# A change to a kernel

A Trainium2 kernel in raw Bass. Each change is traced through the code before it is run; then its result is given, and at the end why.

## The inputs

From the reference program:

~~~python
D_MODEL = 1024
BATCH = 1
SEQ = 256
DEPTH = 1
A_HEADS = 8
A_HEAD_DIM = 64
A_WIDTH = A_HEADS * A_HEAD_DIM
MOBA_BLOCK = 256
MOBA_TOPK = 3
MOBA_Q_CHUNK = 32
B_HEADS = 8
B_NOPE = 64
B_ROPE = 32
B_V = 64
B_WIDTH = B_HEADS * B_V
Q_LORA = 256
KV_LORA = 128
MLA_Q_BLOCK = 128
PEER_HEADS = 8
PEER_NKEYS = 128
PEER_EXPERTS = PEER_NKEYS * PEER_NKEYS
PEER_HALF = 128
PEER_QDIM = 2 * PEER_HALF
PEER_TOPK = 16
PEER_TOKEN_CHUNK = 128
ROPE_THETA = 10000.0
RMS_EPS = 1e-6
IN_WIDTHS = (A_WIDTH, A_WIDTH, A_WIDTH, Q_LORA, KV_LORA, B_ROPE, D_MODEL, D_MODEL)
IN_TOTAL = 3 * A_WIDTH + Q_LORA + KV_LORA + B_ROPE + 2 * D_MODEL
DEPTH_2 = 2
PLE_DIM = 256
N_EVEN = (DEPTH_2 + 1) // 2
N_ODD = DEPTH_2 // 2
A_WIDTH_2 = D_MODEL // 2
A_GROUPS = 4
A_GROUP_DIM = A_WIDTH_2 // A_GROUPS
A_CHUNK = 128
B_HEADS_2 = 4
B_HEAD_DIM = (D_MODEL // 2) // B_HEADS_2
B_WIDTH_2 = B_HEADS_2 * B_HEAD_DIM
B_CONV = 4
B_CHUNK = 64
C_HEADS = 8
C_HEAD_DIM = D_MODEL // (2 * C_HEADS)
Q_BLOCK = 128
def setup_inputs(seed=0):
    out = dict(first_inputs(seed))
    for name, value in second_inputs(seed + 1).items():
        if name != "x":
            out[name + "_2"] = value
    return out
def setup_inputs(seed=0):
    import zlib
    import numpy as np
    out = dict(_drawn_inputs(seed))
    spreads = {}
    factors = {'mix_norm_g': 7.725,
     'q_norm_g': 8.0,
     'kv_norm_g': 8.0,
     'ffn_norm_g': 26.08,
     'gmlp_v_gain_2': 3.643,
     'gdn_a_log_2': 3.092,
     'attn_q_gain_2': 2.991,
     'attn_k_gain_2': 3.301,
     'diff_lambda_2': 5.582,
     'ln_ple_2': 5.002}
    for name, (base, spread) in spreads.items():
        noise = np.random.default_rng([zlib.crc32(name.encode()), seed]).standard_normal(out[name].shape)
        drawn = base * np.exp(spread * noise) if base else spread * noise
        out[name] = __import__('jax').numpy.asarray(drawn.astype(out[name].dtype))
    for name, factor in factors.items():
        out[name] = (out[name] * factor).astype(out[name].dtype)
    return out
~~~

## The kernel

This version passes the check below. Parts that the changes do not touch are left out, as marked.

~~~python
from contextlib import ExitStack
import math
import numpy as np
import concourse.bass as bass
from concourse import mybir
F32 = mybir.dt.float32
F32R = mybir.dt.float32r
BF16 = mybir.dt.bfloat16
FP16 = mybir.dt.float16
U32 = mybir.dt.uint32
I32 = mybir.dt.int32
ACT = mybir.ActivationFunctionType
ALU = mybir.AluOpType
AX_X = mybir.AxisListType.X
P = 128
SEQ, D = 256, 1024
NT = SEQ // P
KD = D // P
# ... lines 19 to 26 left out
PE_H, NKEYS, TOPK = 8, 128, 16
# ... lines 28 to 31 left out
GATE = 2.0 ** 15
# ... lines 33 to 36 left out
RING = 4
AHEAD = 3
# ... lines 39 to 43 left out
R_START, R_QUERY, R_LAST, R_EVEN, R_MLP, R_PLE, R_ODD = 0, 1, 2, 3, (4, 7), (5, 8), 6
# ... lines 45 to 55 left out
R_LAM = R_SG + 128
R_ALOG = R_LAM + 256
# ... lines 58 to 64 stand in the diff
    def rows(name, src, blocks, c0, width):
        first[name] = len(plan)
        plan.extend((src, "row", k, c0, width) for k in blocks)
    def cols(name, src, blocks):
        first[name] = len(plan)
# ... lines 70 to 88 left out
    for layer in range(2):
# ... lines 90 to 98 left out
        for f in range(D_FF // P + 1):
            if f < D_FF // P:
                plan.append((f"w_mlp1_{layer}", "col", f, 0, D))
            if f:
                plan.append((f"w_mlp2_{layer}", "row", f - 1, 0, D))
        rows(f"gate{layer}", f"w_gate_{layer}", range(KD), 0, D)
# ... lines 105 to 120 stand in the diff
LOOPS.update({FIRST[f"mlp{n}"] + MLP_SKIP: MLP_ROUNDS for n in range(2)})
SOLVE = [
# ... lines 123 to 174 left out
def program(nc, ins, out):
    ctx = ExitStack()
    with ctx:
        base = -(-nc.sbuf_base // 32) * 32
        def at(name, offset, shape, dtype=F32):
            return nc.alloc_sbuf_tensor_at(name, shape, dtype, offset=base + offset)
        sems = {}
        def sem(name):
            name = SHARED.get(name, (name, 0))[0]
            if name not in sems:
                sems[name] = ctx.enter_context(nc.semaphore(name))
            return sems[name]
        def upto(name, value):
            return value + SHARED.get(name, (name, 0))[1]
        KB = 1024
        BIG, HT, MISC = 48 * KB, 176 * KB, 192 * KB
        w_raw = at("w_raw", 0, [P, RING, 1024])
        w_hi = at("w_hi", 16 * KB, [P, RING, 1024], F32R)
        w_lo = at("w_lo", 32 * KB, [P, RING, 1024], F32R)
        hT = at("hT", HT, [P, 2, KD, SEQ], F32R)
        hT_hi, hT_lo = hT[:, 0], hT[:, 1]
        misc_at = [MISC]
        def small(name, shape, dtype=F32):
            size = (2 if dtype in (BF16, FP16) else 4) * int(np.prod(shape[1:]))
            t = at(name, misc_at[0], shape, dtype)
            misc_at[0] += -(-size // 32) * 32
            return t
        ident = small("ident", [P, P])
# ... lines 203 to 208 left out
        HOT2 = misc_at[0]
# ... lines 210 to 212 left out
        gH = small("gH", [P, SEQ, 2], FP16)
        HOT1 = misc_at[0]
# ... lines 215 to 222 stand in the diff
        masks = at("masks", GT_AT, [P, 6, P])
        ones = at("ones", HOT2 + 3 * KB + KB // 2, [P, P])
# ... lines 225 to 227 left out
        rstd = small("rstd", [P, 2])
# ... lines 229 to 240 left out
        gc = small("gc", [P, 8])
        egc = small("egc", [P, 8])
# ... lines 243 to 248 stand in the diff
        def big(name, kb, shape, dtype=F32):
            assert kb * KB + 4 * int(np.prod(shape[1:])) <= 128 * KB, name
            return at(name, BIG + int(kb * KB), shape, dtype)
        X = big("X", 120, [P, NT, D])
# ... lines 253 to 277 left out
        sums = big("sums", 119.625, [P, 16, 2])
# ... lines 279 to 285 stand in the diff
        tk_s2 = big("tk_s2", 104, [P, 256])
        tk_v = big("tk_v", 105, [P, NT, 16, TOPK])
        tk_i = big("tk_i", 107, [P, NT, 16, TOPK], U32)
        tk_if = big("tk_if", 109, [P, NT, 16, TOPK])
        tk_bv = big("tk_bv", 111, [P, NT, PE_H, TOPK])
        tk_bp = big("tk_bp", 112, [P, NT, PE_H, TOPK], U32)
        tk_pa = big("tk_pa", 113, [P, 2, NT, PE_H, TOPK], U32)
        tk_pf = big("tk_pf", 115, [P, 2, NT, PE_H, TOPK])
# ... lines 294 to 302 stand in the diff
        RD = big("RD", 93, [P, NT, P])
# ... lines 304 to 359 left out
        p_lo = big("p_lo", 45, [P, 2, SEQ], F32R)
# ... lines 361 to 367 stand in the diff
        norm_banks = [col[0], col[1], mb[0], mb[1]]
# ... lines 369 to 382 left out
        def have_rstd(eng, which, t=NT - 1):
            eng.wait_ge(sem("rstd"), NT * which + t + 1)
# ... lines 385 to 388 left out
        key_bits = acc[0][:, P + SEQ:P + SEQ + NKEYS // 2]
# ... lines 390 to 396 stand in the diff
        rope_ps = [col[1], mb[0]]
        head_r = col[0][:, 0:32]
# ... lines 399 to 425 left out
        def acc_full(eng, g, bank):
            if bank < 3:
                eng.wait_ge(sem("acc_full"), 3 * GROUPS.index(g) + bank + 1)
            else:
                used(eng, last_of[g])
        def used(eng, j, i=0):
            eng.wait_ge(sem(f"used{j % RING}"), upto(f"used{j % RING}", j // RING + i + 1))
        @block.sync
        def _(sp):
            sp.dma_start(X[:, 0, :], x_dram[:, 0, :]).then_inc(sem("x0_in"), 16)
            sp.dma_start(cols[:, :], ins["cols"]).then_inc(sem("cols_in"), 16)
            def load(j, src=None, i=0):
                s = j % RING
                use = j // RING + i
                if j >= RING:
                    sp.wait_ge(sem(f"hi{s}"), upto(f"hi{s}", use))
                    sp.wait_ge(sem(f"lo{s}"), upto(f"lo{s}", use))
# ... lines 443 to 446 left out
                sp.dma_start(dst, src_of(j) if src is None else src).then_inc(sem(f"raw{s}"), 16)
            j = 0
            while j < len(PLAN):
                if j == RING:
                    sp.dma_start(pos_i[:, :], ins["positions"]).then_inc(sem("pos_in"), 16)
                    sp.dma_start(rows_f[:, :], ins["freqs"].to_broadcast([P, N_FREQ])).then_inc(
                        sem("freq_in"), 16)
# ... lines 454 to 466 stand in the diff
                    sp.dma_start(rows[:, :], ins["rows"].to_broadcast([P, R_ALL])).then_inc(
# ... lines 468 to 479 left out
            for b in range(4):
                t, c = b // 2, slice((b % 2) * 512, (b % 2 + 1) * 512)
# ... lines 482 to 488 stand in the diff
            def hi_in(j, i=0):
                pe.wait_ge(sem(f"hi{j % RING}"), upto(f"hi{j % RING}", j // RING + i + 1))
            def lo_in(j, i=0):
                pe.wait_ge(sem(f"lo{j % RING}"), upto(f"lo{j % RING}", j // RING + i + 1))
# ... lines 493 to 495 left out
            def row_chunk(j, i, hi, lo, first, last, freed=None, second_half=None, order=range(NT),
                          bank_free=None, by_half=False, freed_at=lambda t, n: 2 * t + n + 1):
                s = j % RING
                chunk_in(j, i)
                turns = [(t, n) for t in order for n in range(2)]
                if by_half:
                    turns = [(t, n) for n in range(2) for t in order]
                for i, (t, n) in enumerate(turns):
                    if t and n == 0 and second_half:
                        second_half()
                    if bank_free:
                        bank_free(t, n)
                    a, b = splits_of(j)[n]
                    o = acc[2 * t + n][:, 0:b - a]
                    if first and freed:
                        pe.wait_ge(sem(freed), upto(freed, freed_at(t, n)))
                    mm(o, hi(t), w_hi[:, s, a:b], start=first, stop=False)
                    mm(o, hi(t), w_lo[:, s, a:b], start=False, stop=False)
                    m = mm(o, lo(t), w_hi[:, s, a:b], start=False, stop=last)
                    if last and i < 3:
                        m.then_inc(sem("acc_full"), 1)
                m.then_inc(sem(f"used{s}"), 1)
            def row_group(g, freed, hi=None, lo=None, blocks=None, norm=None, before=None,
                          stream=None, last_by_half=False, **chunk):
                j0 = FIRST[g]
                hi = hi or (lambda k: lambda t: hT_hi[:, k, t * P:(t + 1) * P])
                lo = lo or (lambda k: lambda t: hT_lo[:, k, t * P:(t + 1) * P])
# ... lines 523 to 533 left out
            def col_chunk(j, i, bank, norm=None, hi=hT_hi, lo=hT_lo):
                s = j % RING
                chunk_in(j, i)
                wh = w_hi[:, s, :].rearrange("p (k n) -> p k n", k=KD)
                wl = w_lo[:, s, :].rearrange("p (k n) -> p k n", k=KD)
# ... lines 539 to 560 left out
                pe.wait_ge(sem("hT"), KD * norm + k + 1)
# ... lines 562 to 569 left out
            pe.wait_ge(sem("ident"), 2)
# ... lines 571 to 726 left out
            for n in range(16):
# ... lines 728 to 736 left out
                col_chunk(FIRST["query"] + n, 0, n % 2, norm=T_QUERY if n == 0 else None,
                          hi=hq_hi, lo=hq_lo)
                if n in (5, 8, 12):
                    key_scores((5, 8, 12).index(n))
            def u_chunk(q, r):
                n = r * 4 + q
                if not (isinstance(n, int) and n < 2):
                    pe.wait_ge(sem("u_sum"), n - 1)
                slot = (U0 + q) % RING
# ... lines 746 to 758 stand in the diff
                pe.wait_ge(sem("hot"), s + 1)
                if s >= 2:
                    pe.wait_ge(sem("gated"), s - 1)
                for t in range(QUAD):
                    o = mb[s % 2][:, t * P:(t + 1) * P]
# ... lines 764 to 780 stand in the diff
                    pe.wait_ge(sem("qp"), 15)
# ... lines 782 to 797 left out
            for s in range(0, STEPS, 2):
# ... lines 799 to 801 left out
                u_chunk((s + 1) % 4, (HALF + s + 1) // 4)
            v_round(0, first=True)
# ... lines 804 to 809 stand in the diff
            pe.wait_ge(sem("r_diag"), 1)
# ... lines 811 to 849 left out
            def uv_half(k, t):
                j, rows_ = FIRST["uv"] + k, slice(t * P, (t + 1) * P)
# ... lines 852 to 1170 left out
        def _(act):
            f = nc.scalar.activation
            counts = {}
            def then(ins, name):
                counts[name] = counts.get(name, 0) + 1
                ins.then_inc(sem(name), 1)
                act.wait_ge(sem(name), upto(name, counts[name]))
# ... lines 1178 to 1201 left out
                      ACT.Copy, scale=gain_of(turn, k)).then_inc(sem("hT_hi"), 1)
# ... lines 1203 to 1272 left out
            for u in range(A_H + B_H):
# ... lines 1274 to 1278 left out
                f(Pr[:, u % 2, P:3 * P], Sm[:, u % 2, P:3 * P], ACT.Exp, bias=mx[:, u, 1:2],
                  scale=-1.0, accum_out=sums[:, u, 1:2]).then_inc(sem("exp"), 1)
# ... lines 1281 to 1312 left out
            def key_scores(b):
                for t in range(NT):
                    act.wait_ge(sem("scT"), 2 * b + t + 1)
                    f(SC[:, t, 4 * b:4 * b + 4, :].rearrange("p a n -> p (a n)"), mb[t][:, :],
                      ACT.Copy, scale=rstd[:, t:t + 1]).then_inc(sem("sc"), 1)
            for n in range(16):
                if n == 3:
                    for k in range(KD):
                        if k % 2 == 0:
                            act.wait_ge(sem("fullT"), k + 2)
                        f(hT_hi[:, k, :], block_of(T_EXPERTS, k), ACT.Copy).then_inc(
                            sem("hT_hi"), 1)
# ... lines 1325 to 1328 left out
                f(QPT[:, n, :], col[n % 2][:, 0:SEQ], ACT.Copy).then_inc(sem("qp"), 1)
            def u_chunk(q, r):
# ... lines 1331 to 1336 stand in the diff
                tok = slice(QUAD * s, QUAD * s + QUAD)
                gate = mb[s % 2][:, :].rearrange("p (t c) -> p c t", t=QUAD)
                f(act_e[:, known:NKEYS, tok], gate[:, known:NKEYS, :], ACT.Copy).then_inc(
                    sem("gate_kept"), 1)
            def gelu_gated(s):
                n, known = HALF + s, QUAD * (s + 1)
                act.wait_ge(sem("u_sum"), n + 1)
# ... lines 1344 to 1351 stand in the diff
                if q == 1:
# ... lines 1353 to 1357 left out
            for n in range(LOOPED - 4, HALF):
                if n == FILLED_AT - 4:
# ... lines 1360 to 1367 stand in the diff
                split(U0 + HALF + s + AHEAD)
# ... lines 1369 to 1375 stand in the diff
            split(U0 + HALF + STEPS - 1 + AHEAD)
            gelu_gated(STEPS - 1)
            def gated_hi(r, q):
                c = 4 * r + q % 4 if q < 4 else 4 * (r + 1) + q % 4
# ... lines 1380 to 1386 stand in the diff
                    if q < count:
# ... lines 1388 to 1396 stand in the diff
            row_squares("ev_v", (1,))
            split_to(FIRST["zba"] + 7)
# ... lines 1399 to 1407 left out
            for t in range(NT):
                acc_full(act, "zba", 2 * t + 1)
                f(stat[:, 8 * t:8 * t + 8], acc[2 * t + 1][:, 0:8], ACT.Copy,
                  scale=r12[:, t:t + 1]).then_inc(sem("ba"), 1)
            act.wait_ge(sem("sp"), upto("sp", 1))
# ... lines 1413 to 1417 left out
            for t in range(NT):
                acc_full(act, "zba", 2 * t)
                f(Z[:, t, :], acc[2 * t][:, :], ACT.Silu, scale=r12[:, t:t + 1]).then_inc(
# ... lines 1421 to 1425 left out
            act.wait_ge(sem("sp"), upto("sp", 2))
# ... lines 1427 to 1448 left out
            def times_egc(dst, src, ready, name):
                act.wait_ge(sem(ready), upto(ready, 1))
                for t in range(NT):
                    for h in range(G_H):
                        x = f(dst[:, t, h, :], src[:, t, h, :], ACT.Copy,
                              scale=egc[:, 4 * t + h:4 * t + h + 1])
# ... lines 1455 to 1628 left out
        def _(pool):
            g = nc.gpsimd
            counts = {}
            def then(ins, name):
                counts[name] = counts.get(name, 0) + 1
                ins.then_inc(sem(name), 1)
                pool.wait_ge(sem(name), upto(name, counts[name]))
# ... lines 1636 to 1648 left out
            def rest(j, i=0):
                s = j % RING
                pool.wait_ge(sem(f"hi{s}"), upto(f"hi{s}", j // RING + 1 + i))
                if j >= RING:
                    used(pool, j - RING, i)
                w = PLAN[j][4]
                g.tensor_tensor(w_lo[:, s, 0:w], w_raw[:, s, 0:w], w_hi[:, s, 0:w].bitcast(F32),
                                ALU.subtract).then_inc(sem(f"lo{s}"), 1)
            def block_masks():
                pool.wait_ge(sem("gate"), STEPS)
                used(pool, V0 + 1)
                causal_mask(causal1, NEG)
                for c, base in ((0, 0), (1, P), (2, 0)):
                    g.iota(dist[:, c * P:(c + 1) * P], [[-1, P]], base=base, channel_multiplier=1,
                           allow_small_or_imprecise_dtypes=True).then_inc(sem("iota"), 1)
                then(g.memset(ones[:, :], 1.0), "ones")
                def within(m, size):
                    v = masks[:, m, :].rearrange("p (b f) -> p b f", f=size)
                    then(g.memset(masks[:, m, :], 1.0), "masks")
                    then(g.affine_select(out=v, in_=v, compare_op=ALU.is_ge, fill=0.0, base=0,
                                         pattern=[[-size, P // size], [0, size]],
                                         channel_multiplier=1), "masks")
                    then(g.affine_select(out=v, in_=v, compare_op=ALU.is_ge, fill=0.0,
                                         base=size - 1, pattern=[[size, P // size], [0, size]],
                                         channel_multiplier=-1), "masks")
                def triangle(m, base, step, mult):
                    v = masks[:, m, :]
                    then(g.affine_select(out=v, in_=v, compare_op=ALU.is_ge, fill=0.0, base=base,
                                         pattern=[[step, P]], channel_multiplier=mult), "masks")
                for m, size in ((0, 16), (1, 64), (2, 64), (3, 16), (5, 32)):
                    within(m, size)
                triangle(0, -1, -1, 1)
                triangle(1, -1, 1, -1)
                triangle(2, 0, 1, -1)
                then(g.tensor_tensor(masks[:, 4, :], masks[:, 5, :], masks[:, 3, :], ALU.subtract),
                     "masks")
                then(g.tensor_tensor(masks[:, 5, :], ones[:, :], masks[:, 5, :], ALU.subtract),
                     "masks")
                pool.wait_ge(sem("wst_in"), 16)
                g.affine_select(out=WST[:, :, :], in_=WST[:, :, :], compare_op=ALU.is_ge, fill=0.0,
                                base=0, pattern=[[0, M_G], [1, P]], channel_multiplier=-1).then_inc(
                    sem("wst"), 1)
            then(g.memset(minus_half[:, :], -0.5), "half")
            norms = [0]
            def row_rstd():
                for t in range(NT):
# ... lines 1695 to 1698 left out
                    g.tensor_tensor(rstd[:, r], ms[:, r], minus_half[:, r], ALU.pow).then_inc(
                        sem("rstd"), 1)
# ... lines 1701 to 1757 left out
            def delta_and_gmlp_maps():
# ... lines 1759 to 1769 left out
                for t in range(NT):
                    for m in range(M_G):
                        i = 4 * t + m
                        x = UV[:, t, 512 + m * P:512 + (m + 1) * P]
                        last = g.tensor_scalar(x, x, gsum[:, i:i + 1], gvar[:, i:i + 1], ALU.add,
# ... lines 1775 to 1778 left out
                                ALU.mult).then_inc(sem("gv"), 1)
                pool.wait_ge(sem("dec"), 4)
# ... lines 1781 to 1786 stand in the diff
                if j in norm_at:
                    row_rstd()
                if j == FIRST["zba"] + 3:
                    have_rstd(pool, R_LAST)
                    g.tensor_scalar(r12, rstd[:, :], 1.0, None, ALU.mult).then_inc(sem("r1_kept"), 1)
                if j == FIRST["zba"] + 5:
# ... lines 1793 to 1795 left out
                    g.tensor_tensor(r12, r12, rstd[:, :], ALU.mult).then_inc(sem("r12"), 1)
                for layer in range(2):
                    if j == FIRST[f"gate{layer}"]:
                        row_rstd()
                        have_rstd(pool, R_MLP[layer])
# ... lines 1801 to 1807 stand in the diff
                    with pool.Fori(0, LOOPS[j]) as i:
# ... lines 1809 to 1842 left out
        def _(dve):
            v = nc.vector
            counts = {}
            def then(ins, name="dve"):
                counts[name] = counts.get(name, 0) + 1
                ins.then_inc(sem(name), 1)
                dve.wait_ge(sem(name), upto(name, counts[name]))
# ... lines 1850 to 1852 left out
            def over(ap, shape, axis):
                return ap.unsqueeze(axis).to_broadcast(shape)
# ... lines 1855 to 1864 left out
                        dve.wait_ge(sem("hT_hi"), KD * turn + k + 2)
# ... lines 1866 to 1869 left out
                        op0=ALU.mult, op1=ALU.subtract).then_inc(sem("hT"), 1)
# ... lines 1871 to 1896 left out
            def residual(g, old=X, unscale=1.0):
                for t, n, a in banks(g):
                    c = slice(n * 512, (n + 1) * 512)
                    if g.startswith("mlp"):
                        x = v.scalar_tensor_tensor(out=X[:, t, c], in0=a[:, :], scalar=rsq[:, t:t + 1],
                                                   in1=old[:, t, c], op0=ALU.mult, op1=ALU.add)
                    elif unscale != 1.0:
                        x = v.scalar_tensor_tensor(out=X[:, t, c], in0=a[:, :], scalar=unscale,
                                                   in1=old[:, t, c], op0=ALU.mult, op1=ALU.add)
                    else:
                        x = v.tensor_tensor(X[:, t, c], a[:, :], old[:, t, c], ALU.add)
                    x.then_inc(sem("ev_" + g), 1)
# ... lines 1909 to 2035 left out
            gated = {}
# ... lines 2037 to 2075 left out
            for k in range(KD):
                if k % 2 == 0:
                    dve.wait_ge(sem("hT_hi"), KD * T_EXPERTS + k + 2)
                v.tensor_tensor(hT_lo[:, k, :], block_of(T_EXPERTS, k),
                                hT_hi[:, k, :].bitcast(F32), ALU.subtract).then_inc(sem("hT"), 1)
            summed = [0]
            def both_halves():
                n = summed[0]
# ... lines 2084 to 2090 stand in the diff
            def room(columns):
                cost = columns + 230
# ... lines 2093 to 2108 left out
            dve.wait_ge(sem("ev_wout"), upto("ev_wout", 4))
            dve.wait_ge(sem("iota"), 1)
            dve.wait_ge(sem("hT"), KD * (T_EXPERTS + 1))
# ... lines 2112 to 2122 left out
            first = first_ps.rearrange("p (t h a) -> p t h a", t=NT, h=PE_H)
# ... lines 2124 to 2177 left out
            then(v.reciprocal(stat[:, 16:32], stat[:, 16:32]))
            dve.wait_ge(sem("dve"), picked)
# ... lines 2180 to 2185 stand in the diff
            then(v.tensor_scalar(gH[:, :, :], twice(mb[0][:, 0:SEQ]), GATE, None, ALU.mult))
            then(v.scalar_tensor_tensor(out=gL[:, :, :], in0=twice(mb[0][:, 0:SEQ]), scalar=GATE,
# ... lines 2188 to 2216 left out
            def apply_gates(s):
                dve.wait_ge(sem("gate"), s + 1)
                known = HALF + s
# ... lines 2220 to 2222 left out
                dve.wait_ge(sem("gelu"), known)
                e = act_e[:, 0:known, tok]
                v.tensor_tensor(e, gate[:, 0:known, :], e, ALU.mult).then_inc(sem("gated"), 1)
            def merge(s):
                dve.wait_ge(sem("gelu"), HALF + s + 1)
                dve.wait_ge(sem("gate_kept"), s + 1)
                dve.wait_ge(sem("gated"), s + 1)
# ... lines 2230 to 2238 stand in the diff
            gate_hots(0)
            both_halves()
            first_hot(1)
            second_hot(1)
# ... lines 2243 to 2249 stand in the diff
                if s + 2 < STEPS:
# ... lines 2251 to 2253 left out
                if s:
# ... lines 2255 to 2262 stand in the diff
                s = j % RING
                dve.wait_ge(sem(f"hi{s}"), upto(f"hi{s}", j // RING + 1 + i))
# ... lines 2265 to 2280 stand in the diff
            for t in range(NT):
                have_rstd(dve, R_LAST, t)
# ... lines 2283 to 2297 left out
            then(v.tensor_tensor(sp_e, sp_e, sp_x, ALU.min), "sp")
            def softplus():
                dve.wait_ge(sem("sp_exp"), upto("sp_exp", 1))
                then(v.tensor_scalar(sp_u, sp_e, 1.0, None, ALU.add), "sp")
# ... lines 2302 to 2532 left out
            dve.wait_ge(sem("hT"), KD * (T_ODD + 1))
# ... lines 2534 to 2640 left out
def kernel(**inputs):
# ... lines 2642 to 2658 left out
    arrays = {
# ... lines 2660 to 2673 left out
        "w_out": a["w_out"][0],
        "w_query": col_form(a["w_peer_query"][0]),
# ... lines 2676 to 2681 stand in the diff
        "w_out_e": a["w_out_e_2"][0],
        "w_qkv_o": a["w_qkv_o_2"][0],
# ... lines 2684 to 2694 left out
    ins = {k: nc.dram_tensor(f"in_{k}", x.shape, mybir.dt.from_np(x.dtype),
# ... lines 2696 to 2700 left out
~~~

## The check

Each version is built for the chip and then run in the instruction-level simulator with its race detector on. The run must end, and the outputs must be finite and agree with the reference within bounds. A version can fail by a data race, a semaphore race, a deadlock, NaN or inf, wrong values, a read of memory that it has not written, or a refusal by the build. The simulator fills memory that was never written with NaN and refuses most reads of bytes that still belong to an earlier tile.

## Change 1, to the kernel above

~~~diff
--- before.py
+++ after.py
@@ -58,7 +58,12 @@
 R_DT = R_ALOG + 4
 R_ALL = R_DT + 4
 N_FREQ = A_DH // 2 + B_ROPE // 2
-ROWS_OVER = -(-R_ALL // SEQ)
+SPARSE = 32
+DENSE = SEQ - SPARSE
+PARTS = P // SPARSE
+SLOTS = PE_H * TOPK // PARTS
+PACK = 2 * SLOTS + 1
+ROWS_OVER = -(-R_ALL // DENSE)
 OUT_ORDER = [(n, b) for b in range(4) for n in range(2)]
 def chunk_plan():
     plan, first = [], {}
@@ -105,16 +110,22 @@
         rows(f"ple{layer}", f"w_ple_{layer}", range(PLE // P), 0, D)
     return plan, first
 PLAN, FIRST = chunk_plan()
-GROUPS = ["qk", "vc", "ga", "qup", "kvup", "br_a", "br_b", "wout", "v", "zba", "uv", "out_e",
+GROUPS = ["qk", "vc", "ga", "qup", "kvup", "br_a", "br_b", "wout", "zba", "uv", "out_e",
           "mlp0", "gate0", "ple0", "q1", "k1", "mlp1", "gate1", "ple1"]
 U0, V0 = FIRST["u"], FIRST["v"]
-HALF = NKEYS // 2
 LOW_BESIDE = {u: FIRST["gb"] + k for k, u in enumerate((2, 3, 5, 6, 8, 9, 11, 13, 15), 1)}
 QUAD = 4
-BETWEEN = 2180
+BETWEEN = 1910
+STEPS = DENSE // QUAD
+HALF = NKEYS - STEPS
 FILLED_AT = HALF - 4
-STEPS = SEQ // QUAD
 LOOPED = HALF - 4
+DOT_AT = [4 + 60 * j // SLOTS for j in range(SLOTS)]
+WEIGHTS_AT = 68
+ROW_AT = [70 + 54 * j // SLOTS for j in range(SLOTS)]
+TILES_AT = DOT_AT + ROW_AT
+SPARSE_GELU = 17
+POOL_LO = 3
 MLP_SKIP = 3
 MLP_ROUNDS = (D_FF // P - 2) // 2
 LOOPS = {U0: NKEYS // 4, V0: NKEYS // 4}
@@ -215,8 +226,7 @@
         hot1_hi = small("hot1_hi", [P, 2, 4, NKEYS], FP16)
         hot1_lo = small("hot1_lo", [P, 2, 4, NKEYS], FP16)
         key_row = small("key_row", [P, NKEYS], FP16)
-        W0_hi = at("W0_hi", HOT2, [P, 2, SEQ], F32R)
-        W0_lo = at("W0_lo", HOT1, [P, 2, SEQ], F32R)
+        W0 = at("W0", HOT2, [P, 2, 2, DENSE], F32R)
         causal = at("causal", GT_AT, [P, 3 * P])
         causal1 = at("causal1", HOT2 + 2 * KB, [P, 3 * P])
         WST = at("WST", HOT2, [P, M_G, P])
@@ -243,6 +253,10 @@
         gl = small("gl", [P, 16])
         mx1 = small("mx1", [P, 16, 2])
         sum1 = small("sum1", [P, 16, 2])
+        sparse_in = small("sparse_in", [P, PACK])
+        sparse_dot = small("sparse_dot", [P, SLOTS])
+        sparse_w = small("sparse_w", [P, SLOTS])
+        fold = small("fold", [P, SPARSE])
         assert base + misc_at[0] <= nc.sbuf_usable_end, misc_at[0]
         r12 = sum1[:, 0, :]
         rsq = sum1[:, 1, :]
@@ -279,7 +293,7 @@
         M = big("M", 0, [P, NT, D])
         cT_hi = big("cT_hi", 98, [P, 3, SEQ], F32R)
         cT_lo = big("cT_lo", 101, [P, 3, SEQ], F32R)
-        act_e = big("act_e", 0, [P, NKEYS, SEQ])
+        act_e = big("act_e", 0, [P, NKEYS, DENSE])
         QPT = big("QPT", 64, [P, 16, SEQ])
         KST = big("KST", 80, [P, 16, NKEYS])
         SC = big("SC", 88, [P, NT, 16, NKEYS])
@@ -294,9 +308,13 @@
         tk_c = big("tk_c", 117, [P, 256])
         tk_sel = big("tk_sel", 118, [P, 2, NT, PE_H, TOPK])
         tk_e = big("tk_e", 96, [P, PE_H, TOPK, TOPK])
-        W_hi = at("W_hi", HT, [P, 4, SEQ], F32R)
-        W_lo = at("W_lo", HT + 12 * KB, [P, 4, SEQ], F32R)
-        XB = at("XB", HT + 4 * KB, [P, NT, D])
+        W = at("W", HT, [P, 4, 2, DENSE], F32R)
+        expert_rows = [at(f"expert_rows{i}", HT + (8 + 4 * i) * KB, [P, D]) for i in range(2)]
+        sparse_pack = big("sparse_pack", 112, [P, PARTS, PACK])
+        sparse_h = big("sparse_h", 112, [P, D])
+        sparse_sum = big("sparse_sum", 116, [P, D])
+        outT = big("outT", 65, [P, 8, DENSE])
+        outT_lo = big("outT_lo", 73, [P, 8, DENSE])
         rows = big("rows", 0, [P, R_ALL])
         hq_hi = big("hq_hi", 0, [P, KD, SEQ], F32R)
         hq_lo = big("hq_lo", 8, [P, KD, SEQ], F32R)
@@ -361,7 +379,6 @@
         G2 = big("G2", 81, [P, NT, D])
         x_dram = ins["x"].rearrange("(t p) d -> p t d", p=P)
         out_dram = out.rearrange("(t p) d -> p t d", p=P)
-        x_spill = nc.dram_tensor("x_spill", [P, NT * D], F32).ap()
         acc = [ctx.enter_context(nc.psum_tensor(f"acc{i}", [P, 512], F32)) for i in range(4)]
         col = [ctx.enter_context(nc.psum_tensor(f"col{i}", [P, 512], F32)) for i in range(2)]
         mb = [ctx.enter_context(nc.psum_tensor(f"mb{i}", [P, 512], F32)) for i in range(2)]
@@ -390,7 +407,9 @@
         gH_bits, gL_bits = first_ps, acc[1][:, 0:SEQ]
         key_ps, gH_ps, gL_ps = pairs_of(key_bits), pairs_of(gH_bits), pairs_of(gL_bits)
         gelu_ps = [acc[2], acc[3]]
-        sum_ps = [acc[2][:, SEQ:2 * SEQ], acc[3][:, SEQ:2 * SEQ]]
+        sum_ps = [acc[2][:, SEQ:SEQ + DENSE], acc[3][:, SEQ:SEQ + DENSE]]
+        v_bank = acc + col + mb
+        both_of = lambda bank: bank[:, 0:2 * DENSE].rearrange("p (a s) -> p a s", a=2)
         ba = stat[:, 0:16].rearrange("p (t n) -> p t n", t=NT)
         inv1 = stat[:, 8:40].rearrange("p (w t) -> p w t", t=NT)
         turns_ps = col[0][:, 0:4 * N_FREQ].rearrange("p (t a f) -> p t a f", t=NT, a=2)
@@ -454,13 +473,8 @@
                 if j == FIRST["query"] + 5:
                     sp.wait_ge(sem("ev_wout"), upto("ev_wout", 4))
                     sp.dma_start(KST[:, :, :], ins["sub_keys"]).then_inc(sem("keys_in"), 16)
-                if j == FIRST["query"] + 8:
-                    sp.wait_ge(sem("ev_wout"), upto("ev_wout", 4))
-                    sp.dma_start(x_spill, X[:, :, :]).then_inc(sem("x_spilled"), 16)
                 if j == FIRST["zba"]:
                     used(sp, V0 + 1)
-                    sp.wait_ge(sem("x_spilled"), 16)
-                    sp.dma_start(XB[:, :, :], x_spill).then_inc(sem("x_back"), 16)
                     sp.wait_ge(sem("gate"), STEPS)
                     sp.dma_start(WST[:, :, :], ins["gmlp_w"]).then_inc(sem("wst_in"), 16)
                     sp.wait_ge(sem("W_lo"), ROWS_OVER)
@@ -482,7 +496,6 @@
                 sp.wait_ge(sem("x_ple1"), upto("x_ple1", b + 1))
                 sp.dma_start(out_dram[:, t, c], X[:, t, c]).then_inc(sem("stored"), 16)
             sp.wait_ge(sem("stored"), 64)
-            sp.wait_ge(sem("x_spilled"), 16)
         @block.tensor
         def _(pe):
             mm = nc.tensor.matmul
@@ -746,13 +759,13 @@
                 hi_in(U0 + q, r)
                 wh = w_hi[:, slot, :].rearrange("p (k n) -> p k n", k=KD)
                 wl = w_lo[:, slot, :].rearrange("p (k n) -> p k n", k=KD)
-                both = col[q % 2][:, :].rearrange("p (a s) -> p a s", a=2)
+                both = both_of(col[q % 2])
                 for k in range(KD):
-                    mm(both, wh[:, k, :], hT[:, :, k, :], start=k == 0, stop=k == KD - 1,
+                    mm(both, wh[:, k, :], hT[:, :, k, 0:DENSE], start=k == 0, stop=k == KD - 1,
                        skip_group_check=True)
                 lo_in(U0 + q, r)
                 for k in range(KD):
-                    m = mm(both[:, 0, :], wl[:, k, :], hT_hi[:, k, :], start=False,
+                    m = mm(both[:, 0, :], wl[:, k, :], hT_hi[:, k, 0:DENSE], start=False,
                            stop=k == KD - 1, skip_group_check=True)
                 m.then_inc(sem(f"used{slot}"), 1)
             def gates(s):
@@ -764,17 +777,65 @@
                     mm(o, hot2[:, s % 2, t, :], hot1_hi[:, s % 2, t, :], start=True, stop=False)
                     m = mm(o, hot2[:, s % 2, t, :], hot1_lo[:, s % 2, t, :], start=False, stop=True)
                 m.then_inc(sem("gate"), 1)
+            def bank_ready(b):
+                if b in (6, 7):
+                    pe.wait_ge(sem("gated"), STEPS)
+                elif b in (4, 5):
+                    pe.wait_ge(sem("u_sum"), NKEYS - 5 + b)
+                elif b in (2, 3):
+                    pe.wait_ge(sem("u_gated"), STEPS - 3 + b)
+            def v_chunk(q, r, first=False, last=False):
+                n = r * 4 + q
+                opening, closing = first and q == 0, last and q == 3
+                slot = (V0 + q) % RING
+                gated = W0[:, q, :, :] if first and q < 2 else W[:, q, :, :]
+                pe.wait_ge(sem("W_hi"), n + 1)
+                pe.wait_ge(sem("W_lo"), n + 1)
+                hi_in(V0 + q, r)
+                if closing:
+                    lo_in(V0 + q, r)
+                def wide(b):
+                    mm(both_of(v_bank[b]), w_hi[:, slot, b * P:(b + 1) * P], gated, start=opening,
+                       stop=closing, skip_group_check=True)
+                def narrow(b):
+                    return mm(v_bank[b][:, 0:DENSE], w_lo[:, slot, b * P:(b + 1) * P], gated[:, 0, :],
+                              start=False, stop=closing, skip_group_check=True)
+                if closing:
+                    for b in range(8):
+                        wide(b)
+                        m = narrow(b)
+                        if b < 7:
+                            m.then_inc(sem("v_full"), 1)
+                else:
+                    for b in (6, 7, 4, 0, 1, 2, 5, 3) if opening else range(8):
+                        if opening:
+                            bank_ready(b)
+                        wide(b)
+                    lo_in(V0 + q, r)
+                    for b in range(8):
+                        m = narrow(b)
+                m.then_inc(sem(f"used{slot}"), 1)
             def v_round(r, first=False, last=False):
                 for q in range(4):
-                    n = r * 4 + q
-                    hi, lo = (W0_hi, W0_lo) if first and q < 2 else (W_hi, W_lo)
-                    pe.wait_ge(sem("W_hi"), n + 1)
-                    pe.wait_ge(sem("W_lo"), n + 1)
-                    row_chunk(V0 + q, r, lambda t: hi[:, q, t * P:(t + 1) * P],
-                              lambda t: lo[:, q, t * P:(t + 1) * P],
-                              first and q == 0, last and q == 3,
-                              second_half=(lambda: pe.wait_ge(sem("u_gated"), STEPS))
-                              if first and q == 0 else None)
+                    v_chunk(q, r, first, last)
+            def expert_sums():
+                def turn_out(t, n):
+                    wide_ = P if t == 0 else P - SPARSE
+                    for b in range(4):
+                        m = pe.transpose(acc[2 * t + n][0:wide_, b * P:(b + 1) * P],
+                                         outT[:, 4 * n + b, t * P:t * P + wide_], ident[:, :])
+                    return m
+                pe.wait_ge(sem("out_sum"), 4)
+                turn_out(0, 0).then_inc(sem("outX"), 1)
+                pe.wait_ge(sem("fold"), 1)
+                pe.wait_ge(sem("tile_used"), 2 * SLOTS)
+                for n in range(2):
+                    mm(acc[2 + n][P - SPARSE:P, :], fold[:, :], sparse_sum[:, n * 512:(n + 1) * 512],
+                       start=True, stop=True, skip_group_check=True)
+                pe.wait_ge(sem("out_sum"), 8)
+                turn_out(0, 1).then_inc(sem("outX"), 1)
+                turn_out(1, 0).then_inc(sem("outX"), 1)
+                turn_out(1, 1).then_inc(sem("outX"), 1)
             block_in(T_EXPERTS, KD - 1)
             for q in range(4):
                 if q == 0:
@@ -804,6 +865,7 @@
             with pe.Fori(1, NKEYS // 4 - 1) as r:
                 v_round(r)
             v_round(NKEYS // 4 - 1, last=True)
+            expert_sums()
             raw_T(T_EVEN, "ev_v")
             row_group("zba", "ev_v", norm=T_EVEN)
             pe.wait_ge(sem("ones"), 1)
@@ -1331,6 +1393,19 @@
                 split(U0 + q + AHEAD, r)
                 act.wait_ge(sem("u_sum"), r * 4 + q + 1)
                 f(act_e[:, r * 4 + q, :], sum_ps[q % 2], ACT.Gelu).then_inc(sem("gelu"), 1)
+            def sparse_inputs():
+                act.wait_ge(sem("packed"), 1)
+                for g in range(PARTS):
+                    nc.scalar.dma_start(sparse_in[g * SPARSE:(g + 1) * SPARSE, :],
+                                        sparse_pack[P - SPARSE:P, g, :]).then_inc(
+                        sem("sparse_in"), 16)
+            def sparse_tokens():
+                act.wait_ge(sem("sparse_in"), 16 * PARTS)
+                for g in range(PARTS):
+                    nc.scalar.dma_start(sparse_h[g * SPARSE:(g + 1) * SPARSE, :],
+                                        X[P - SPARSE:P, 1, :]).then_inc(sem("sparse_h"), 16)
+                nc.scalar.dma_start(sparse_sum[:, :], ins["ffn_row"].to_broadcast([P, D])).then_inc(
+                    sem("sparse_h"), 16)
             def keep_gates(s):
                 act.wait_ge(sem("gate"), s + 1)
                 known = HALF + s
@@ -1344,8 +1419,8 @@
                 if s >= 2:
                     act.wait_ge(sem("u_gated"), s - 1)
                 x = f(gelu_ps[s % 2][:, 0:known], sum_ps[s % 2][:, 0:known], ACT.Gelu)
-                if known < SEQ:
-                    x = f(act_e[:, n, known:SEQ], sum_ps[s % 2][:, known:SEQ], ACT.Gelu)
+                if known < DENSE:
+                    x = f(act_e[:, n, known:DENSE], sum_ps[s % 2][:, known:DENSE], ACT.Gelu)
                 x.then_inc(sem("gelu"), 1)
             assert done[0] == U0 + AHEAD
             for q in range(4):
@@ -1360,8 +1435,11 @@
                     act.wait_ge(sem("best"), upto("best", 1))
                     f(tk_bv[:, :, :, :], tk_bv[:, :, :, :], ACT.Exp).then_inc(sem("best_exp"), 1)
                 u_chunk(n % 4, n // 4)
-            act.wait_ge(sem("x_spilled"), 16)
             for s in range(STEPS - 1):
+                if s == 2:
+                    sparse_inputs()
+                if s == 6:
+                    sparse_tokens()
                 keep_gates(s)
                 if s:
                     gelu_gated(s - 1)
@@ -1369,7 +1447,7 @@
             keep_gates(STEPS - 1)
             gelu_gated(STEPS - 2)
             def first_hi(q):
-                f(W0_hi[:, q, :], act_e[:, q, :], ACT.Copy).then_inc(sem("W_hi"), 1)
+                f(W0[:, q, 0, :], act_e[:, q, :], ACT.Copy).then_inc(sem("W_hi"), 1)
             act.wait_ge(sem("gated"), STEPS)
             first_hi(0)
             first_hi(1)
@@ -1380,7 +1458,7 @@
                 q, n = q % 4, r if q < 4 else r + 1
                 if not (isinstance(c, int) and c < 4):
                     used(act, V0 + q, n - 1)
-                f(W_hi[:, q, :], act_e[:, c, :], ACT.Copy).then_inc(sem("W_hi"), 1)
+                f(W[:, q, 0, :], act_e[:, c, :], ACT.Copy).then_inc(sem("W_hi"), 1)
             def v_round(r, count=4):
                 for q in range(4):
                     split(V0 + q + AHEAD, r)
@@ -1388,9 +1466,21 @@
                         gated_hi(r, q + 2)
             act.wait_ge(sem("u_gated"), STEPS)
             v_round(0)
-            with act.Fori(1, NKEYS // 4 - 1) as r:
+            with act.Fori(1, SPARSE_GELU) as r:
+                v_round(r)
+            act.wait_ge(sem("tile_used"), SLOTS)
+            f(sparse_w[:, :], sparse_dot[:, :], ACT.Gelu,
+              scale=sparse_in[:, 2 * SLOTS:PACK]).then_inc(sem("sparse_act"), 1)
+            with act.Fori(SPARSE_GELU, NKEYS // 4 - 1) as r:
                 v_round(r)
             v_round(NKEYS // 4 - 1, count=2)
+            for b in range(8):
+                if b < 7:
+                    act.wait_ge(sem("v_full"), b + 1)
+                else:
+                    used(act, V0 + NKEYS - 1)
+                f(outT_lo[:, b, :], v_bank[b][:, DENSE:2 * DENSE], ACT.Copy).then_inc(
+                    sem("out_lo"), 1)
             done[0] = FIRST["zba"] + AHEAD
             row_squares("ev_v", (0,))
             turned(T_EVEN)
@@ -1781,6 +1871,26 @@
                 g.tensor_tensor(heads(decQ), heads(decAT),
                                 masks[:, 2, :].unsqueeze(1).to_broadcast([P, 8, P]),
                                 ALU.mult).then_inc(sem("dec_q"), 1)
+            def expert_tile(i):
+                j, name = i % SLOTS, "u_rows" if i < SLOTS else "expert_v"
+                if i >= 2:
+                    pool.wait_ge(sem("tile_used"), i - 1)
+                g.indirect_dma_start(
+                    expert_rows[i % 2][:, :], None, ins[name],
+                    bass.IndirectOffsetOnAxis(ap=sparse_in[:, j:j + 1].bitcast(U32), axis=0)).then_inc(
+                    sem(f"tile_in{i % 2}"), 16)
+            def value_stage():
+                pool.wait_ge(sem("sparse_in"), 16 * PARTS)
+                used(pool, U0 + NKEYS - 1)
+                expert_tile(0)
+                expert_tile(1)
+                block_masks()
+                for n in range(NKEYS):
+                    if n % 4 == POOL_LO:
+                        rest(V0 + POOL_LO + AHEAD, n // 4)
+                    for i in range(2 * SLOTS - 2):
+                        if TILES_AT[i] == n:
+                            expert_tile(i + 2)
             norm_at = [FIRST[name] + 3 for name in ("qk", "query", "zba", "gate0", "q1", "gate1")]
             j = 1
             while j < len(PLAN):
@@ -1801,7 +1911,7 @@
                         g.tensor_tensor(rsq, rstd[:, :], rstd[:, :], ALU.mult).then_inc(
                             sem("rsq"), 1)
                 if j == V0 + AHEAD:
-                    block_masks()
+                    value_stage()
                     j = FIRST["zba"] + AHEAD
                     continue
                 if j in LOOPS and j != V0:
@@ -2084,7 +2194,8 @@
                 used(dve, U0 + n)
                 if n >= 2:
                     dve.wait_ge(sem("gelu"), n - 1)
-                v.tensor_reduce(sum_ps[n % 2], col[n % 2][:, :].rearrange("p (a s) -> p s a", a=2),
+                v.tensor_reduce(sum_ps[n % 2],
+                                col[n % 2][:, 0:2 * DENSE].rearrange("p (a s) -> p s a", a=2),
                                 AX_X, ALU.add).then_inc(sem("u_sum"), 1)
                 summed[0] += 1
             spent = [0]
@@ -2180,6 +2291,18 @@
             then(v.tensor_tensor(bv, bv, over(stat[:, 16:32], [P, 16, TOPK], 2), ALU.mult), "picks")
             while summed[0] < FILLED_AT:
                 both_halves()
+            top = slice(P - SPARSE, P)
+            key_of = [tk_sel[top, m, 1, :, :].rearrange("p h k -> p (h k)").rearrange(
+                "p (g s) -> p g s", g=PARTS) for m in range(2)]
+            then(v.scalar_tensor_tensor(out=sparse_pack[top, :, 0:SLOTS].bitcast(U32), in0=key_of[0],
+                                        scalar=float(NKEYS), in1=key_of[1], op0=ALU.mult,
+                                        op1=ALU.add))
+            then(v.tensor_copy(sparse_pack[top, :, SLOTS:2 * SLOTS],
+                               tk_bv[top, 1, :, :].rearrange("p h k -> p (h k)").rearrange(
+                                   "p (g s) -> p g s", g=PARTS)))
+            have_rstd(dve, R_QUERY)
+            then(v.tensor_copy(sparse_pack[top, :, 2 * SLOTS:PACK],
+                               over(rstd[top, 1:2], [SPARSE, PARTS, 1], 1)), "packed")
             dve.wait_ge(sem("pk_T"), upto("pk_T", 1))
             def twice(m):
                 return over(m, [P, SEQ, 2], 2)
@@ -2230,9 +2353,9 @@
                 e = act_e[:, HALF + s, 0:QUAD * (s + 1)]
                 v.tensor_tensor(e, gelu_ps[s % 2][:, 0:QUAD * (s + 1)], e, ALU.mult).then_inc(
                     sem("u_gated"), 1)
-            def gated_lo(c, q, hi=W_hi, lo=W_lo):
+            def gated_lo(c, q, pair=W):
                 dve.wait_ge(sem("W_hi"), c + 1)
-                v.tensor_tensor(lo[:, q, :], act_e[:, c, :], hi[:, q, :].bitcast(F32),
+                v.tensor_tensor(pair[:, q, 1, :], act_e[:, c, :], pair[:, q, 0, :].bitcast(F32),
                                 ALU.subtract).then_inc(sem("W_lo"), 1)
             first_hot(0)
             second_hot(0)
@@ -2243,7 +2366,6 @@
             gate_hots(1)
             while summed[0] < HALF:
                 both_halves()
-            dve.wait_ge(sem("x_spilled"), 16)
             for s in range(STEPS):
                 if s:
                     both_halves()
@@ -2255,8 +2377,8 @@
                     merge(s - 1)
                 if s + 2 < STEPS:
                     gate_hots(s + 2)
-            gated_lo(0, 0, W0_hi, W0_lo)
-            gated_lo(1, 1, W0_hi, W0_lo)
+            gated_lo(0, 0, W0)
+            gated_lo(1, 1, W0)
             both_halves()
             merge(STEPS - 1)
             def weight_lo(j, i):
@@ -2265,16 +2387,55 @@
                 used(dve, j - RING, i)
                 v.tensor_tensor(w_lo[:, s, :], w_raw[:, s, :], w_hi[:, s, :].bitcast(F32),
                                 ALU.subtract).then_inc(sem(f"lo{s}"), 1)
-            with dve.Fori(0, NKEYS // 4 - 1) as r:
-                for q in range(4):
-                    gated_lo(r * 4 + q + 2, (q + 2) % 4)
+            def sparse_ready():
+                dve.wait_ge(sem("sparse_h"), 16 * (PARTS + 1))
+                then(v.tensor_tensor(sparse_h[:, :], sparse_h[:, :], sparse_sum[:, :], ALU.mult))
+                v.tensor_reduce(fold[:, :], ident[:, :].rearrange("p (g m) -> p m g", g=PARTS), AX_X,
+                                ALU.add).then_inc(sem("folds"), 1)
+                dve.wait_ge(sem("folds"), 1)
+                v.tensor_scalar(fold[:, :], fold[:, :], GATE, None, ALU.mult).then_inc(
+                    sem("fold"), 1)
+            def expert_tile(i):
+                j, rows_ = i % SLOTS, expert_rows[i % 2]
+                dve.wait_ge(sem(f"tile_in{i % 2}"), 16 * (i // 2 + 1))
+                if i < SLOTS:
+                    x = v.tensor_tensor_reduce(rows_[:, :], rows_[:, :], sparse_h[:, :], 1.0, 0.0,
+                                               ALU.mult, ALU.add, sparse_dot[:, j:j + 1])
+                elif j == 0:
+                    x = v.tensor_scalar(sparse_sum[:, :], rows_[:, :], sparse_w[:, 0:1], None,
+                                        ALU.mult)
+                else:
+                    dve.wait_ge(sem("tile_used"), i)
+                    x = v.scalar_tensor_tensor(out=sparse_sum[:, :], in0=rows_[:, :],
+                                               scalar=sparse_w[:, j:j + 1], in1=sparse_sum[:, :],
+                                               op0=ALU.mult, op1=ALU.add)
+                x.then_inc(sem("tile_used"), 1)
+            for n in range(NKEYS):
+                r, q = n // 4, n % 4
+                if n + 2 < NKEYS:
+                    gated_lo(n + 2, (n + 2) % 4)
+                if q != POOL_LO:
                     weight_lo(V0 + q + AHEAD, r)
-            for q in range(4):
-                if q < 2:
-                    gated_lo(NKEYS - 2 + q, q + 2)
-                weight_lo(V0 + q + AHEAD, NKEYS // 4 - 1)
-            dve.wait_ge(sem("x_back"), 16)
-            residual("v", XB, 1.0 / GATE)
+                if n == 1:
+                    sparse_ready()
+                if n == WEIGHTS_AT:
+                    dve.wait_ge(sem("sparse_act"), 1)
+                    then(v.tensor_tensor(sparse_w[:, :], sparse_w[:, :], sparse_in[:, SLOTS:2 * SLOTS],
+                                         ALU.mult))
+                for i in range(2 * SLOTS):
+                    if TILES_AT[i] == n:
+                        expert_tile(i)
+            for b in range(8):
+                dve.wait_ge(sem("out_lo"), b + 1)
+                v.tensor_tensor(outT[:, b, :], v_bank[b][:, 0:DENSE], outT_lo[:, b, :],
+                                ALU.add).then_inc(sem("out_sum"), 1)
+            for t in range(NT):
+                for n in range(2):
+                    dve.wait_ge(sem("outX"), 2 * t + n + 1)
+                    c = slice(n * 512, (n + 1) * 512)
+                    v.scalar_tensor_tensor(out=X[:, t, c], in0=acc[2 * t + n][:, :],
+                                           scalar=1.0 / GATE, in1=X[:, t, c], op0=ALU.mult,
+                                           op1=ALU.add).then_inc(sem("ev_v"), 1)
             dve.wait_ge(sem("ev_v"), upto("ev_v", 4))
             turned(T_EVEN)
             dve.wait_ge(sem("rows_in"), 16)
@@ -2676,6 +2837,8 @@
         "sub_keys": keys.transpose(3, 0, 1, 2).reshape(P, 16, NKEYS),
         "expert_u": col_form(a["peer_expert_u"][0].T),
         "expert_v": a["peer_expert_v"][0],
+        "u_rows": a["peer_expert_u"][0],
+        "ffn_row": a["ffn_norm_g"],
         "w_in_e": w_in_e,
         "w_qkv_e": col_form(w_in_e[:, 1024:2560]),
         "gmlp_w": a["gmlp_ws_2"][0].transpose(2, 0, 1),
~~~

### Trace

1. The hunks, in order.
   - Constants: DENSE = 256 − 32 = 224, STEPS = 56, HALF = 72, PARTS = 4, SLOTS = 32, PACK = 65, and the tables DOT_AT, ROW_AT and POOL_LO = 3. "v" leaves GROUPS.
   - SBUF: `W0` at HOT2; `W`, `expert_rows` at HT; `sparse_pack`, `sparse_h`, `sparse_sum`, `outT`, `outT_lo` in BIG; four small tiles in MISC; `act_e` becomes 128 x 224. `x_spill` and `XB` go.
   - PSUM: `v_bank`, `both_of`, `sum_ps` of 224 columns.
   - SP: spill and reload DMAs removed; the WST load stays under `if j == FIRST["zba"]:`.
   - PE: new `v_chunk`, `bank_ready`, `expert_sums`.
   - ACT: `sparse_inputs`, `sparse_tokens`, a split v loop, the `out_lo` copies.
   - Pool: `expert_tile` and `value_stage`, the latter replacing the bare `block_masks()` call.
   - DVE: packing, `sparse_ready`, `expert_tile`, an unrolled v loop with `if q != POOL_LO:`, and the final sums.
   - Inputs `u_rows` and `ffn_row` added.

2. Constants by hand. HALF = 72 is a multiple of 4, so `u_chunk((s + 1) % 4, (HALF + s + 1) // 4)` gives n = 73 at s = 0, as needed. TILES_AT runs from 4 to 4 + 58 = 62, then from 70 to 70 + 52 = 122. The weights at 68 fall between the two passes. ACT's Gelu comes after round 16, that is, once chunks below 68 are served. The counts agree.

3. Space and overlaps. `W` takes 4·2·224·4 = 7168 bytes, below 8 KiB, and the two expert tiles end at HT + 16 KiB. `W0` takes 3584 bytes and ends exactly where `ones` begins (HOT2 + 3.5 KiB). `act_e` takes 114688 bytes, ending at 112 KiB where `sparse_pack` starts. MISC grows by 288 + 3·128 = 672 bytes; the starting total is in left-out lines, so it cannot be formed. Could `W0` overwrite live hot tiles? ACT does `act.wait_ge(sem("gated"), STEPS)` before `first_hi(0)`, and those products need every gate matmul; that closes it.

4. Operand rules. `both_of` covers 2·224 = 448 fp32 columns, 1792 bytes, inside one 2 KiB bank. The narrow product accumulates on columns 0 to 223 that the opening wide product wrote. The opening wide product of each bank starts the group once, which matches the PSUM rule in the Trainium skill that a group's first matmul clears the bank's bits. Pool touches only SBUF and DRAM in the added code. Nothing here is refused on the printed lines.

5. The sparse inputs. DVE writes `sparse_pack[top, :, ...]` in three parts, each followed by a wait, and the last raises "packed". ACT waits for that and issues four DMAs into `sparse_in`, 16 each, 64 in all. `sparse_tokens` waits for 64 before overwriting the 112 KiB region with `sparse_h`, so the pack has been read. Five DMAs raise "sparse_h" to 80 = 16·(PARTS + 1), which DVE awaits. Pool waits for 64 before using indices, and for `used(pool, U0 + NKEYS - 1)` before its gathers land on hT. These close.

6. Who writes the low halves of the V weights? DVE does `weight_lo(V0 + q + AHEAD, r)` for q = 0, 1, 2: V0+3, V0+4, V0+5 in round 0. Pool does `rest(V0 + POOL_LO + AHEAD, n // 4)` at n = 3: V0+6, then V0+10 at n = 7, up to V0+130 at n = 127. V0 to V0+2 come from Pool's ordinary loop before `j == V0 + AHEAD`. Every chunk has exactly one writer. The old DVE loop wrote all four itself, so Pool is now on the path of the V stream.

7. When does Pool reach n = 3? `value_stage` calls `expert_tile(0)`, `expert_tile(1)`, then `block_masks()`, and only then enters `for n in range(NKEYS)`. Inside `block_masks`, `pool.wait_ge(sem("gate"), STEPS)` is met after the gates. `used(pool, V0 + 1)` is met, because chunks V0 and V0+1 have their low halves already and `gated_lo(0, 0, W0)` and `gated_lo(1, 1, W0)` run before the loop. The masks follow, then `pool.wait_ge(sem("wst_in"), 16)`.

8. Who raises "wst_in"? The printed line is SP's `sp.dma_start(WST[:, :, :], ins["gmlp_w"]).then_inc(sem("wst_in"), 16)`, under `if j == FIRST["zba"]:`. The V group is 128 chunks, and zba = V0 + 128 since Pool's `rest` ends at V0+130 and resumes at zba + AHEAD. So SP gets there only after issuing all 128 V loads.

9. Can SP issue them while Pool waits? `load` has `sp.wait_ge(sem(f"lo{s}"), upto(f"lo{s}", use))` for j >= RING: loading V0+10 needs the low half of V0+6, the slot's previous tenant. Only Pool's `rest` at n = 3 makes it. SP therefore stops at V0+10, before zba. Pool stands at "wst_in", before n = 3. Each needs the other.

10. Is there another way out? The Pool hunk offsets (+90 after the ACT hunks, 1781 becoming 1871) leave no edit inside `block_masks`, and the SP hunk prints the zba block with its DMA unchanged after the two removed lines. The removed `x_spilled` wait is not what held SP. The loop's left-out lines still have to place V loads before j = zba. Before the change Pool could sit at "wst_in" because DVE supplied every low half; that freedom is gone.

11. What else stops? PE's `v_chunk` for V0+6 blocks at `lo_in(V0 + q, r)`. DVE blocks at the third expert tile: TILES_AT[2] = 7 needs `tile_in0` at 32, while Pool's `expert_tile(2)` is issued at n = 4, also after `block_masks`. This second route depends on the same stuck wait.

12. The final part. `out_lo` follows `v_full`, the transposes wait for `out_sum`, and `fold` scales by GATE to match the final 1/GATE. No fault appears there on the printed lines, and the run would not get that far. The cycle Pool → wst_in → SP → lo of V0+6 → Pool is certain on every schedule and precedes any output. The forecast is a hang early in the value stage.

Verdict before the run: it deadlocks (chance of passing: 4 in 100).

### Result

The version deadlocked.

~~~text
DeadlockException: Deadlock detected!
simulate(): machine quiescent with 26 timeline(s) still parked — deadlock:
  core 0 I-12861: parked on SemWait { wait: SyncWait { sync_type: semaphore, id: 156, ant_name: Some("W_hi"), wait_mode: sem_ge_imm, wait_value: Some(10), wait_reg: None }, receive_overhead_ns: 7 }
  core 0 I-14495: parked on SemWait { wait: SyncWait { sync_type: semaphore, id: 111, ant_name: Some("lo1"), wait_mode: sem_ge_reg, wait_value: None, wait_reg: Some("SP_tmp_478") }, receive_overhead_ns: 0 }
  core 0 I-4512: parked on SemWait { wait: SyncWait { sync_type: semaphore, id: 111, ant_name: Some("lo1"), wait_mode: sem_ge_reg, wait_value: None, wait_reg: Some("PE_tmp_4478") }, receive_overhead_ns: 29 }
[cut]
~~~

## Trying a fix

Steps 7 to 10 found it: SP and PE are parked at "lo1", likely the slot of V0+6, which Pool never reaches. "W_hi" 10 is DVE in `gated_lo(9, 1)`, before step 11's tile. The message is cut before Pool. The WST wait must follow Pool's loop.

~~~diff
--- before.py
+++ after.py
@@ -1775,4 +1775,5 @@
                 then(g.tensor_tensor(masks[:, 5, :], ones[:, :], masks[:, 5, :], ALU.subtract),
                      "masks")
+            def gmlp_mask():
                 pool.wait_ge(sem("wst_in"), 16)
                 g.affine_select(out=WST[:, :, :], in_=WST[:, :, :], compare_op=ALU.is_ge, fill=0.0,
@@ -1892,4 +1893,5 @@
                         if TILES_AT[i] == n:
                             expert_tile(i + 2)
+                gmlp_mask()
             norm_at = [FIRST[name] + 3 for name in ("qk", "query", "zba", "gate0", "q1", "gate1")]
             j = 1
~~~

Pool can now serve V0+6 to V0+130, so SP reaches the zba block and raises "wst_in" without a circular wait. Its gathers need tiles that DVE consumes at the same n, and those need only earlier low halves. No count or space changes, and WST keeps its wait before masking. The risk is a race, a stale region or a wrong sparse value later in the V stage, which the first run never reached. Chance of passing: 77 in 100.

The patched version passed the check.

The run confirms the cause: with `gmlp_mask()` after the loop the check passes, though the patched version was not run on a chip. The patch cures the cycle and gives up only the mask's place before the last V chunks. "The WST wait must follow Pool's loop" is too strong: after the `rest` at n = 119 would do. "Those need only earlier low halves" is also false: DVE waits for "sparse_h" and "sparse_act" too.

## Why change 1 failed

The rule comes from the code: no engine may wait for what needs its own later work. Before the change the same wait stood in `block_masks()`, but DVE's loop made all four low halves of a round, so Pool could stand there while SP went on. A chip would hang too: the waits are in the program, and the Trainium skill's page on debugging hangs lists unsatisfiable semaphore waits as a cause.

The trace in hindsight. The trace's forecast was right. Steps 7 to 9 decided it, and for the real cause. Step 11 is false where it says "DVE blocks at the third expert tile": at n = 7 the loop runs `gated_lo(9, 1)` first, so the `tile_in0` wait for 32 is not reached. The MISC total left open in step 3 did not make the build fail, which is shown only in that it ran. Steps 8 and 10 rested in part on SP's left-out loop lines. No second fault was named, and the pass of the patched version showed none.

To carry over. When a change hands an engine a share of a streamed weight conversion, check every wait that engine meets before its last share, and whether what it waits for, here a DMA queued behind loads, needs a share that the engine has still to make.
